# A change to a kernel

A Trainium2 kernel in raw Bass for eight cores. Each change is traced through the code before it is run; then its result is given, and at the end why.

## The inputs

From the reference program:

~~~python
D_MODEL = 1024
BATCH = 16
SEQ = 2048
DEPTH = 2
DEC_BATCH = 128
DEC_SEQ = 8
PAST_LEN = 16384
PAGE_SIZE = 128
N_HEADS = 8
N_KV_HEADS = 2
HEAD_DIM = 64
GQA_GROUP = N_HEADS // N_KV_HEADS
ATTN_WIDTH = N_HEADS * HEAD_DIM
KV_WIDTH = N_KV_HEADS * HEAD_DIM
POOL_WINDOWS = (2, 4, 8, 16)
POOL_WIDTH = D_MODEL - ATTN_WIDTH
POOL_GROUP = POOL_WIDTH // len(POOL_WINDOWS)
POOL_HIST = max(POOL_WINDOWS) - 1
MIX_WIDTH = ATTN_WIDTH + POOL_WIDTH
IN_WIDTH = ATTN_WIDTH + 2 * KV_WIDTH + POOL_WIDTH
WINDOW = 128
BLOCK = WINDOW
ROT_DIM = HEAD_DIM // 4
ROPE_THETA = 500000.0
D_FF = 4 * D_MODEL
N_META = 16
RMS_EPS = 1e-5
kernel_name = "hymba_pool_swa_sink_hybrid_step"
def setup_inputs(seed: int = 0) -> dict:
    key = jax.random.key(seed)
    ks = jax.random.split(key, 17)
    n = lambda k, s, sc=1.0: jax.random.normal(k, s, jnp.float32) * sc
    return {
        "x_prompt": n(ks[0], (BATCH, SEQ, D_MODEL)),
        "x_sample": n(ks[1], (DEC_BATCH, DEC_SEQ, D_MODEL)),
        "cache_k": n(ks[2], (DEPTH, DEC_BATCH, WINDOW, N_KV_HEADS, HEAD_DIM)),
        "cache_v": n(ks[3], (DEPTH, DEC_BATCH, WINDOW, N_KV_HEADS, HEAD_DIM)),
        "state_pool": n(ks[4], (DEPTH, DEC_BATCH, POOL_HIST, POOL_WIDTH)),
        "meta_tokens": n(ks[5], (N_META, D_MODEL)),
        "ln1": 1.0 + n(ks[6], (DEPTH, D_MODEL), 0.02),
        "w_in": n(ks[7], (DEPTH, D_MODEL, IN_WIDTH), D_MODEL ** -0.5),
        "attn_sinks": n(ks[8], (DEPTH, N_HEADS), 0.5),
        "pool_w": n(ks[9], (DEPTH, len(POOL_WINDOWS), POOL_GROUP, POOL_GROUP), POOL_GROUP ** -0.5),
        "pool_scale": 1.0 + n(ks[10], (DEPTH, POOL_WIDTH), 0.1),
        "w_out": n(ks[11], (DEPTH, MIX_WIDTH, D_MODEL), MIX_WIDTH ** -0.5),
        "ln2": 1.0 + n(ks[12], (DEPTH, D_MODEL), 0.02),
        "w_up": n(ks[13], (DEPTH, D_MODEL, D_FF), D_MODEL ** -0.5),
        "w_down": n(ks[14], (DEPTH, D_FF, D_MODEL), D_FF ** -0.5),
        "ln_f": 1.0 + n(ks[15], (D_MODEL,), 0.02),
    }
~~~

## The kernel

This version passes the check below. Parts that the changes do not touch are left out, as marked.

~~~python
import contextlib
import numpy as np
import ml_dtypes
import concourse.bass as bass
import concourse.mybir as mybir
from concourse.bass_utils import run_bass_kernel_spmd
F32 = mybir.dt.float32
BF16 = mybir.dt.bfloat16
AF = mybir.ActivationFunctionType
ALU = mybir.AluOpType
AX = mybir.AxisListType
D = 1024
L = 2
NCORES = 8
SEQ = 2048
PAST = 16384
NEG = -30000.0
SCALE = 0.125
EPS = 1e-5
WINS = (2, 4, 8, 16)
NTOK = 16 + 2 * SEQ + 128
NH = 3
WR = 4
NP = 16
GROUPS = [
# ... lines 26 to 29 left out
AHEAD = 4.0
START = """
# ... lines 32 to 39 left out
UPB, DNB, ATB = (0, 1), (2, 3), (4, 5, 6, 7)
def _bf(a):
    return np.asarray(a, dtype=np.float32).astype(ml_dtypes.bfloat16)
# ... lines 43 to 84 left out
    def __init__(self, bank, k):
        self.bank, self.k = bank, k
class Tile:
    def __init__(self, n, g, kind, seq, r, col, kb):
        self.n, self.g, self.kind, self.seq, self.r, self.col, self.kb = n, g, kind, seq, r, col, kb
        self.l = g.l
        self.kv_only = kind == "M" and g.l == 1
        self.rope = 0 if kind == "M" else 17 if kind == "S" else 1 + r
        self.mask = 2 if kind == "M" else 1 if r == 0 else 0
        self.out = kind == "S" or (kind == "P" and r == 15)
        self.par = n % 2
        self.ring = 5 if kind == "M" else 6 if kind == "S" else None
        self.width = 16 if kind == "M" else 128
class Run:
    def __init__(self, seq, col, n, off, hist, tok, last):
        self.seq, self.col, self.n, self.off, self.hist, self.tok, self.last = seq, col, n, off, hist, tok, last
class Group:
    def __init__(self, i, l, m):
        self.i, self.l, self.m = i, l, m
        self.tiles, self.runs, self.blocks = [], [], []
        self.sample = None
        self.n = 0
        self.c0 = 16 if l == 1 and m == 0 else 0
        self.slot = i % NH
class Plan:
    def __init__(self):
        self.groups, self.tiles = [], []
# ... lines 112 to 119 left out
        self.use, self.end, self.steps = {}, {}, []
# ... lines 121 to 126 left out
    def add_group(self, l, m):
# ... lines 128 to 131 left out
        for s in GROUPS[l][m]:
            if s == "M":
                self.tile(g, "M", None, None, 0, 0)
                meta = True
                g.n = 16
            elif s == "S":
                g.sample = self.tile(g, "S", None, None, g.n, None)
                g.runs.append(Run("S", g.n, 128, None, None, 16 + 2 * SEQ, True))
                g.n += 128
            else:
# ... lines 142 to 144 left out
                for r in range(r0, r0 + k):
                    self.tile(g, "P", seq, r, g.n, blk + 1 + r - r0)
# ... lines 147 to 152 left out
    def tile(self, g, kind, seq, r, col, kb):
        t = Tile(len(self.tiles), g, kind, seq, r, col, kb)
        if kind == "P":
            t.ring = sum(1 for o in self.tiles if o.kind == "P") % 5
        t.left = next((o for o in self.tiles if o.l == t.l and o.kind == "P" and (o.seq, o.r) == (seq, (r or 0) - 1)), None)
        if kind == "P" and r == 0:
            t.left = next(o for o in self.tiles if o.l == t.l and o.kind == "M")
        self.tiles.append(t)
        g.tiles.append(t)
        return t
# ... lines 163 to 191 left out
    BANKS = {"rs": 1, "u": 1, "qkv": 2, "tr": 1, "trs": 2, "sc": 2, "pt": 1, "pv": 1, "op": 1, "fd": 2, "kc": 1, "ss": 1, "st": 1, "sv": 1, "sa": 1, "mc": 2, "mt": 1, "mv": 1}
    HELD = {"rs": "nx", "sc": "ex", "ss": "se", "mc": "mx"}
    def needs(self, st):
# ... lines 195 to 244 left out
        def after(o, s):
            if o is None:
                return []
            if o.kv_only:
                return [("tr", o)] if s[0] != "qkv" else [("qkv", o)]
            if o.kind == "S" and s[0] not in ("qkv",):
                return [("trs", o)] if s[0] == "tr" else [("sa", o, 3)]
            if o.kind == "M" and s[0] in ("sc", "ex", "nm", "pt", "pv"):
                return [({"sc": "mc", "ex": "mx", "nm": "mn", "pt": "mt", "pv": "mv"}[s[0]], o)]
            return [(s[0], o) + s[1:]]
# ... lines 255 to 291 left out
        T = st[2]
# ... lines 293 to 312 left out
        last = 0
# ... lines 314 to 349 left out
    def bank(self, b):
        self.nuse[b] += 1
        return Use(b, self.nuse[b] - 1)
    def choose(self, k, own=False):
        n = self.BANKS.get(k, 0)
        idle = [b for b in self.idle if b in ATB or own]
# ... lines 356 to 365 left out
    def first(self, st):
        return st[0] not in ("up", "dn") and (self.owner(st) == 0 or st == ("rs", self.groups[1], 1)) and ("up", 0) not in self.end
    def alone(self, st):
        return (st[1], st[2]) in ((self.groups[0], 1), (self.groups[-1], 3))
# ... lines 370 to 391 left out
        elif k in self.BANKS and st not in self.use:
# ... lines 393 to 423 left out
    def ready(self, st):
        when = self.could(st)
        return when is not None and when <= max(self.clock[self.cost(st)[0][0]], self.clock["pe"]) + 0.1
    def fill(self, slot):
        more = True
        while more:
# ... lines 430 to 442 left out
    def named(self, word):
        k, *at = word.split(".")
        at = [int(x) for x in at]
        if k in ("sq", "rs", "nx", "u", "w", "ws", "me", "ms", "op"):
            return (k, self.groups[at[0]], *at[1:])
        return (k, *at) if k in ("fd", "ps") else (k, self.tiles[at[0]], *at[1:])
    def start(self):
        for word in START.split():
            st = self.named(word)
            self.todo.remove(next(x for x in self.todo if x[2] == st))
            assert self.could(st) is not None, word
            self.put(st)
# ... lines 455 to 470 left out
    def owner(self, st):
        if st[0] == "ps":
            return 0
        if st[0] == "fd":
            return 0 if st[1] == 0 else len(GROUPS[0])
        return st[1].i if st[0] in ("sq", "rs", "nx", "u", "w", "ws", "me", "ms", "op") else st[1].g.i
# ... lines 477 to 509 left out
    def end_up(self, u):
        self.put(("up", u))
    def end_dn(self, s):
        self.put(("dn", s))
# ... lines 514 to 598 left out
def cast_in(i, q):
    return i <= stored_in(q)
def stored_in(q):
    return 1 + q % 2
def build_program():
    nc = bass.Bass("TRN2", target_bir_lowering=False)
    dt_in = lambda n, s, d=F32: nc.dram_tensor(n, list(s), d, kind="ExternalInput").ap()
    dt_out = lambda n, s: nc.dram_tensor(n, list(s), F32, kind="ExternalOutput").ap()
    dt_tmp = lambda n, s, d: nc.dram_tensor(n, list(s), d, kind="Internal").ap()
# ... lines 608 to 638 left out
    STEPS, groups, use = plan.steps, plan.groups, plan.use
    first_group = {0: groups[0], 1: groups[len(GROUPS[0])]}
    alone_norms = [(groups[0], 1), (groups[-1], 3)]
    stack = contextlib.ExitStack()
    def sb(name, shape, dt=F32):
        return stack.enter_context(nc.sbuf_tensor("s_" + name, list(shape), dt))
    def sbn(name, n, shape, dt=F32):
        return [sb("%s%d" % (name, i), shape, dt) for i in range(n)]
    def sem(name):
        return stack.enter_context(nc.semaphore(name))
    h_t = sbn("h", NH, [128, 8, 512])
# ... lines 650 to 659 left out
    onef_t = sb("onef", [128, 128])
    masks_t = sb("masks", [128, 6, 256], BF16)
    rope_t = sb("rope", [128, 18, 32])
    gain_t = sb("gain", [128, 5, 8])
# ... lines 664 to 670 left out
    sq_t = sbn("sq", 2, [128, 512])
    acc_t = sb("acc", [128, 512])
# ... lines 673 to 698 left out
    ps_all = stack.enter_context(nc.psum_tensor("ps_all", [128, 8, 512], F32))
    ps_t = [ps_all[:, i, :] for i in range(8)]
# ... lines 701 to 704 left out
    def P_of(t):
        return P_other if t.g.i == 0 and t.n % 2 else P_t[:]
    def qk_of(t):
        return qk_other if t.g.i == 0 and t.n % 2 else qk_t[:]
    qS_t = P_t[0:64, 4:8, :].rearrange("p h s -> p (h s)")
    kcT_t = PT_t[0:64, 4:8, :, :].rearrange("p h f t -> p (h f t)").rearrange("p (j k t) -> p j k t", j=4, k=2)
    FULL = [sem("full%d" % b) for b in range(8)]
    FREE = [sem("free%d" % b) for b in range(8)]
    D_H = [sem("d_h%d" % i) for i in range(NH)]
    D_H0 = [sem("d_h_first%d" % i) for i in range(4)]
    D_WUP = [sem("d_wup%d" % i) for i in range(WR)]
    D_WDN = [sem("d_wdn%d" % i) for i in range(WR)]
    C_WUP = [sem("c_wup%d" % i) for i in range(WR)]
    C_WDN = [sem("c_wdn%d" % i) for i in range(WR)]
    D_SUP = [sem("d_upstore%d" % i) for i in range(WR)]
    D_SDN = [sem("d_dnstore%d" % i) for i in range(WR)]
    D_CVT = [sem("d_cvt%d" % i) for i in range(2)]
    D_WIN = [[sem("d_win%d_%d" % (l, i)) for i in range(3)] for l in range(L)]
    D_WOUT = [sem("d_wout%d" % l) for l in range(L)]
    D_PW, D_ID, D_ONES, D_MASK, D_SMASK = sem("d_pw"), sem("d_ident"), sem("d_ones"), sem("d_masks"), sem("d_smasks")
    D_ROPE, D_PSC, D_SINK, D_GAIN, D_RC, D_SINKC = sem("d_rope"), sem("d_pscale"), sem("d_sinkb"), sem("d_gain"), sem("d_rcount"), sem("d_sinkc")
    D_KC = [sem("d_kc%d" % i) for i in range(2)]
    D_VC = [sem("d_vc%d" % i) for i in range(2)]
    D_HIST, D_NPS, D_NPP, D_KVF, D_OUT = sem("d_hist"), sem("d_nps"), sem("d_npp"), sem("d_kvf"), sem("d_out")
    A_SQ, A_LN, A_R, A_RL = sem("a_square"), sem("a_ln"), sem("a_rstd"), sem("a_relu")
    A_QK, A_SNK, A_SSNK, A_KVF = sem("a_qk_copied"), sem("a_sink_exp"), sem("a_s_sink_exp"), sem("a_kvf")
    V_X, V_RT, V_D, V_TM, V_KF, V_KP = sem("v_normed"), sem("v_ropet"), sem("v_pooled"), sem("v_meta_mean"), sem("v_kf"), sem("v_key_left")
    V_KM, V_KB, A_KT = sem("v_meta_keys"), sem("v_key_block"), sem("a_keys")
    V_MAX, V_NEG, V_SNK, V_DEN, V_RCP, V_P = sem("v_max"), sem("v_neg"), sem("v_sink"), sem("v_den"), sem("v_rcp"), sem("v_P")
    V_SMAX, V_SNEG, V_SSNK, V_SDEN, V_SRCP = sem("v_s_max"), sem("v_s_neg"), sem("v_s_sink"), sem("v_s_den"), sem("v_s_rcp")
    V_MSK, V_SMSK, V_SM = sem("v_mask"), sem("v_s_mask"), sem("v_s_m")
    V_NSINK, V_MMAX, V_MNEG, V_MSHIFT, V_MSUM = sem("v_neg_sink"), sem("v_meta_max"), sem("v_meta_neg"), sem("v_meta_shifted"), sem("v_meta_sum")
    V_MDEN, V_MRCP, V_MP, A_MSNK = sem("v_meta_den"), sem("v_meta_rcp"), sem("v_meta_P"), sem("a_meta_sink_exp")
    V_INIT, V_PW, V_ONES, E_SQ = sem("v_init"), sem("v_pw"), sem("v_ones"), sem("pe_summed")
    P_SUM, P_LO, P_C, P_W, P_INIT = sem("p_sum"), sem("p_lo"), sem("p_chain"), sem("p_window"), sem("p_init")
    def cvt_done(e, i):
        e.wait_ge(D_CVT[i % 2], 16 * (i // 2 + 1))
    def landed_up(p):
        return (C_WUP if cast_in(p // NP, p % NP) else D_WUP)[p % WR]
    def landed_dn(p):
        return (C_WDN if cast_in(p // NP, p % NP) else D_WDN)[p % WR]
    converts = [(win_d[:, k:k + 2], w_in[1, :, k:k + 2]) for k in range(0, 8, 2)]
    converts += [(wout_d[:, k:k + 2], w_out[1, :, k:k + 2]) for k in range(0, 8, 2)]
    for p_ in range(NP):
        converts.append((up_d[1, p_], w_up[1, p_]))
        converts.append((dn_d[1, p_], w_dn[1, p_]))
    def pooled_norms(g, w):
        return sum(1 for o in plan.norms[:g.norm[w]] if o not in alone_norms)
    def s_index(t, T):
        return 4 * t.l + T
    def norm_x(g):
        return x_t[g.i % 2]
    def x_done(e, g, w, k):
        if k < 7:
            e.wait_ge(V_X, 7 * g.norm[w] + k + 1)
        else:
            u = use["rs", g, w][0]
            e.wait_ge(FREE[u.bank], u.k + 1)
# ... lines 763 to 768 left out
    def ordinal(*st):
        return nth[st]
    def pe_program(pe):
        def claim(u):
            if u.k:
                pe.wait_ge(FREE[u.bank], u.k)
        def free(u):
            pe.wait_ge(FREE[u.bank], u.k + 1)
        def up(U):
# ... lines 778 to 783 left out
            for k in range(8):
                if U % 32 == 0:
                    x_done(pe, g, 2, k)
                r = pe.matmul(ps_t[u.bank][:, 0:g.n - g.c0], lhsT=wup_t[p % WR][:, k, (i % 2) * 128:(i % 2) * 128 + 128],
                              rhs=x[:, k, g.c0:g.n], start=(k == 0), stop=(k == 7))
            r.then_inc(FULL[u.bank], 1)
        def dn(S):
            g, c, p = groups[S // 32], S % 8, S // 2
            u = use["dn", S][0]
            if S % 2 == 0:
                pe.wait_ge(landed_dn(p), plan.dma["wd", p])
            if c == 0:
                for i in (6, 7):
                    free(use["up", S + i][0])
            claim(u)
            for fc in range(8):
                r = pe.matmul(ps_t[u.bank][:, 0:g.n - g.c0], lhsT=wdn_t[p % WR][:, fc, (c % 2) * 128:(c % 2) * 128 + 128],
                              rhs=aT_t[S // 8 % 2][:, fc, 0:g.n - g.c0], start=(fc == 0), stop=(fc == 7))
            r.then_inc(FULL[u.bank], 1)
        def sums(g, w, c):
            u, m = use["rs", g, w][0], g.norm[w]
            if c == 0:
                claim(u)
                pe.wait_ge(V_ONES, 1)
            pe.wait_ge(A_SQ, 8 * m + c + 1)
            r = pe.matmul(ps_t[u.bank][:, 0:g.n], lhsT=onef_t[:], rhs=sq_t[c % 2][:, 0:g.n], start=(c == 0), stop=(c == 7))
            r.then_inc(E_SQ if c < 7 else FULL[u.bank], 1)
        def rs(g, w):
            u = use["rs", g, w][0]
            pe.wait_ge(P_LO, pooled_norms(g, w) + 1)
            if pooled_norms(g, w) == 0:
                pe.wait_ge(D_ONES, 16)
            claim(u)
            pe.matmul(ps_t[u.bank][:, 0:g.n], lhsT=ones_t[:], rhs=hi_t[:, 0:g.n], start=True, stop=False)
            pe.matmul(ps_t[u.bank][:, 0:g.n], lhsT=ones_t[:], rhs=lo_t[:, 0:g.n], start=False, stop=True).then_inc(FULL[u.bank], 1)
        def uproj(g, f):
            u = use["u", g, f][0]
            if g.m == 0 and f == 0:
                pe.wait_ge(D_WIN[g.l][2], 16)
            x_done(pe, g, 1, 7)
            claim(u)
            for k in range(8):
                r = pe.matmul(ps_t[u.bank][:, 0:g.n], lhsT=win_t[:, k, 768 + f * 128:896 + f * 128], rhs=norm_x(g)[:, k, 0:g.n], start=(k == 0), stop=(k == 7))
            r.then_inc(FULL[u.bank], 1)
        def qkv(t):
            g = t.g
            for u, c0, c1 in ((use["qkv", t][0], 0, 512), (use["qkv", t][1], 512, 768)):
                claim(u)
                for k in range(8):
                    if t is g.tiles[0] and c0 == 0:
                        x_done(pe, g, 1, k)
                        if g.m == 0 and k % 4 == 0:
                            pe.wait_ge(D_WIN[g.l][k // 4], 16)
                    r = pe.matmul(ps_t[u.bank][:, 0:c1 - c0], lhsT=norm_x(g)[:, k, t.col:t.col + 128], rhs=win_t[:, k, c0:c1], start=(k == 0), stop=(k == 7))
                r.then_inc(FULL[u.bank], 1)
        def tr(t):
            u = use["tr", t][0]
            if t is plan.tiles[0]:
                pe.wait_ge(D_ID, 16)
            free(use["qkv", t][1])
            claim(u)
            out = ps_t[u.bank].bitcast(BF16)
            for c in range(5):
                r = pe.transpose(out=out[:, c * 128:(c + 1) * 128], in_=qk_of(t)[:, c * 128:(c + 1) * 128], identity=ident_t[:])
            r.then_inc(FULL[u.bank], 1)
        def trs(t):
            ua, ub = use["trs", t]
            free(use["qkv", t][1])
            claim(ua)
            out = ps_t[ua.bank].bitcast(BF16)
            for hh in range(8):
                r = pe.transpose(out=out[0:64, hh * 128:(hh + 1) * 128], in_=qk_t[:, hh * 64:(hh + 1) * 64], identity=ident_t[:])
            r.then_inc(FULL[ua.bank], 1)
            claim(ub)
            out = ps_t[ub.bank].bitcast(BF16)
            pe.transpose(out=out[0:64, 0:128], in_=qk_t[:, 512:576], identity=ident_t[:])
            pe.transpose(out=out[0:64, 128:256], in_=qk_t[:, 576:640], identity=ident_t[:]).then_inc(FULL[ub.bank], 1)
# ... lines 861 to 880 left out
        def ptr(t, h):
            u = use["pt", t, h][0]
            pe.wait_ge(V_P, ordinal("nm", t, h) + 1)
            claim(u)
            out = ps_t[u.bank].bitcast(BF16)
            for h4 in range(4):
                for hf in range(2):
                    c = (h4 * 2 + hf) * 128
                    r = pe.transpose(out=out[:, c:c + 128], in_=P_of(t)[:, h * 4 + h4, hf * 128:(hf + 1) * 128], identity=ident_t[:])
            r.then_inc(FULL[u.bank], 1)
# ... lines 891 to 904 left out
        def meta_ptr(t):
            u = use["mt", t][0]
            pe.wait_ge(V_MP, 1)
            claim(u)
            out = ps_t[u.bank].bitcast(BF16)
            for hh in range(8):
                r = pe.transpose(out=out[0:16, hh * 128:(hh + 1) * 128], in_=P_meta[:, hh, :], identity=ident_t[:])
            r.then_inc(FULL[u.bank], 1)
        def meta_pv(t):
            u = use["mv", t][0]
            free(use["mt", t][0])
            claim(u)
            for kv in range(2):
                r = pe.matmul(ps_t[u.bank][kv * 64:(kv + 1) * 64, 0:64].rearrange("p (c t) -> p c t", c=4), lhsT=v_t[t.ring][0:16, kv * 64:(kv + 1) * 64],
                              rhs=PT_meta[0:16].rearrange("p (c k) t -> p k c t", k=2)[:, kv], start=True, stop=True, tile_position=(0, kv * 64))
            r.then_inc(FULL[u.bank], 1)
        def values(t):
            return v_t[t.left.ring], v_t[t.ring]
        def pv(t):
            u = use["pv", t][0]
            for h in range(2):
                free(use["pt", t, h][0])
            claim(u)
            for hf, v in enumerate(values(t)):
                for kv in range(2):
                    r = pe.matmul(ps_t[u.bank][kv * 64:(kv + 1) * 64, :].rearrange("p (c t) -> p c t", c=4), lhsT=v[:, kv * 64:(kv + 1) * 64],
                                  rhs=PT_t[:].rearrange("p (c k) f t -> p k f c t", k=2)[:, kv, hf], start=(hf == 0), stop=(hf == 1),
                                  tile_position=(0, kv * 64))
            r.then_inc(FULL[u.bank], 1)
# ... lines 934 to 953 left out
        def fold(l, f):
            if f == 0:
                pe.wait_ge(D_WOUT[l], 16)
                pe.wait_ge(V_PW, 4 * (l + 1))
            for hf, u in enumerate(use["fd", l, f]):
                claim(u)
                pe.matmul(ps_t[u.bank], lhsT=pw_t[:, f, :], rhs=wout_t[:, 4 + f, hf * 512:(hf + 1) * 512], start=True, stop=True).then_inc(FULL[u.bank], 1)
        def kc(t, T):
            u = use["kc", t, T][0]
            pe.wait_ge(D_KC[T % 2], 16 * (s_index(t, T) // 2 + 1))
            claim(u)
            out = ps_t[u.bank].bitcast(BF16)
            for j_ in range(4):
                for kv in range(2):
                    c = (j_ * 2 + kv) * 128
                    r = pe.transpose(out=out[0:64, c:c + 128], in_=kc_t[T % 2][:, j_, kv * 64:(kv + 1) * 64], identity=ident_t[:])
            r.then_inc(FULL[u.bank], 1)
# ... lines 971 to 985 left out
        def st(t, T):
            u = use["st", t, T][0]
            free(use["ss", t, T][0])
            claim(u)
            out = ps_t[u.bank].bitcast(BF16)
            for kv in range(2):
                for hf in range(2):
                    c = (kv * 2 + hf) * 128
                    r = pe.transpose(out=out[:, c:c + 128], in_=P_t[:, (T % 2) * 2 + kv, hf * 128:(hf + 1) * 128], identity=ident_t[:])
            r.then_inc(FULL[u.bank], 1)
# ... lines 996 to 1009 left out
        def sa(t, T):
            u = use["sa", t, T][0]
            free(use["sv", t, T][0])
            claim(u)
            pe.transpose(out=ps_t[u.bank].bitcast(BF16)[:, 0:128], in_=a_t[:, (T % 2) * 128:(T % 2) * 128 + 128], identity=ident_t[:]).then_inc(FULL[u.bank], 1)
# ... lines 1015 to 1058 left out
    def act_program(act):
        def copy(out, in_):
            return act.activation(out=out, in_=in_, func=AF.Copy)
        def filled(u):
            act.wait_ge(FULL[u.bank], u.k + 1)
        def freed(u):
            act.wait_ge(FREE[u.bank], u.k + 1)
        def square(g, w, c):
            m = g.norm[w]
            if w == 1 and g.i == 0 and c % 2 == 0:
                act.wait_ge(D_H0[c // 2], 32 * len(g.runs))
            elif w == 1 and c == 0:
                act.wait_ge(D_H[g.slot], g.h_in)
            elif w == 2:
                freed(use["op", g, c][0])
            elif w == 3:
                freed(use["dn", 32 * g.i + 24 + c][0])
            q = pooled_norms(g, w)
            if (g, w) in alone_norms:
                d = alone_norms.index((g, w))
                if c >= 2:
                    act.wait_ge(E_SQ, 7 * d + c - 1)
                elif m:
                    act.wait_ge(P_SUM, 7 * q)
            elif c >= 2:
                act.wait_ge(P_SUM, 7 * q + max(1, c - 2))
            elif q:
                act.wait_ge(P_SUM, 7 * q - 1 + c)
            act.activation(out=sq_t[c % 2][:, 0:g.n], in_=h_t[g.slot][:, c, 0:g.n], func=AF.Square).then_inc(A_SQ, 1)
        def rstd(g, w):
            u, m = use["rs", g, w][0], g.norm[w]
            filled(u)
            r = ps_t[u.bank][:, 0:g.n]
            act.activation(out=r, in_=r, func=AF.Ln, bias=eps_t[:, 0:1], scale=1.0 / D).then_inc(A_LN, 1)
            act.wait_ge(A_LN, m + 1)
            act.activation(out=r, in_=r, func=AF.Exp, scale=-0.5).then_inc(A_R, 1)
        def uproj(g, f):
            u = use["u", g, f][0]
            filled(u)
            o = ("w", g, f - 1) if f else ("w", groups[g.i - 1], 3) if g.i else None
            if o:
                act.wait_ge(V_D, plan.nw[o] + 1)
            else:
                act.wait_ge(P_INIT, 2)
            for run in g.runs:
                src = ps_t[u.bank][:, run.col:run.col + run.n]
                if run.seq == "S":
                    if g.l == 1 and f == 0:
                        act.wait_ge(D_NPS, 16)
                    r = copy(us_t[:, f, 240:368].rearrange("p (i s) -> p s i", s=16), src.rearrange("p (s i) -> p s i", s=16))
                else:
                    r = copy(ux_t[:, run.off + 16:run.off + 16 + run.n], src)
            r.then_inc(FREE[u.bank], 1)
        def qkv(t):
            u0, u1 = use["qkv", t]
            filled(u0)
            copy(qk_of(t)[:, 0:512], ps_t[u0.bank])
            filled(u1)
            copy(qk_of(t)[:, 512:640], ps_t[u1.bank][:, 0:128])
            if t.out:
                if t.o > 1:
                    act.wait_ge(D_KVF, t.kvf_before)
                copy(kvf_t[:], ps_t[u1.bank][:, 0:256]).then_inc(A_KVF, 1)
            copy(v_t[t.ring][:], ps_t[u1.bank][:, 128:256]).then_inc(A_QK, 1)
        def tr(t):
            if t.kv_only:
                return
            u = use["tr", t][0]
            if t.kind == "M":
                act.wait_ge(V_KM, 1)
            else:
                if copied[t.n]:
                    act.wait_ge(V_KB, sum(copied[:t.n + 1]))
                filled(u)
                copy(kT_t[:, t.kb, :], ps_t[u.bank].bitcast(BF16)[:, 512:640]).then_inc(A_KT, 1)
            copy(qT_t[t.par][:].rearrange("p c t -> p (c t)"), ps_t[u.bank].bitcast(BF16)[:, 0:512]).then_inc(FREE[u.bank], 1)
        def exps(t, h):
            sT = st_t[t.par]
# ... lines 1137 to 1143 left out
            for c2 in range(2):
                for kv, u in enumerate(use["sc", t, h]):
# ... lines 1146 to 1148 left out
                    if c2 == 1:
                        r.then_inc(FREE[u.bank], 1)
            act.activation(out=sT[:, 40 + h * 4:44 + h * 4], in_=sT[:, 32 + h * 4:36 + h * 4], func=AF.Exp).then_inc(A_SNK, 1)
        def pT(t):
            u = use["pt", t, 0][0]
            filled(u)
            copy(PT_t[:, 0:4, :, :].rearrange("p h f t -> p (h f t)"), ps_t[u.bank].bitcast(BF16)).then_inc(FREE[u.bank], 1)
        def pv(t):
            u = use["pv", t][0]
            filled(u)
            copy(mix_t[:, 0:4, t.col:t.col + 128], ps_t[u.bank].rearrange("p (c t) -> p c t", c=4)).then_inc(FREE[u.bank], 1)
        def meta_exps(t):
            sT = st_t[t.par]
            act.wait_ge(V_MSHIFT, 2)
            for kv, u in enumerate(use["mc", t]):
                act.activation(out=P_meta.rearrange("p (c k) s -> p k c s", k=2)[:, kv], in_=ps_t[u.bank][:, 0:64].rearrange("p (c k) -> p c k", c=4),
                               func=AF.Exp).then_inc(FREE[u.bank], 1)
            act.activation(out=sT[:, 40:48], in_=sT[:, 32:40], func=AF.Exp).then_inc(A_MSNK, 1)
        def meta_pT(t):
            u = use["mt", t][0]
            filled(u)
            copy(PT_meta[0:16], ps_t[u.bank].bitcast(BF16)[0:16, :].rearrange("p (h t) -> p h t", h=8)[:, :, 0:16]).then_inc(FREE[u.bank], 1)
        def meta_pv(t):
            u = use["mv", t][0]
            filled(u)
            copy(mix_t[:, 0:4, 0:16], ps_t[u.bank][:, 0:64].rearrange("p (c t) -> p c t", c=4)).then_inc(FREE[u.bank], 1)
        def up(U):
            g, i = groups[U // 32], U % 8
            u = use["up", U][0]
            filled(u)
            x = ps_t[u.bank][:, 0:g.n - g.c0]
            act.activation(out=x, in_=x, func=AF.Relu).then_inc(A_RL, 1)
            if i == 0 and U >= 16:
                filled(use["dn", U - 9][0])
            act.wait_ge(A_RL, U + 1)
            act.activation(out=aT_t[U // 8 % 2][:, i, 0:g.n - g.c0], in_=x, func=AF.Square).then_inc(FREE[u.bank], 1)
        def fold(l, f):
            u = use["fd", l, f][0]
            filled(u)
            copy(wout_t[:, 4 + f, 0:512], ps_t[u.bank]).then_inc(FREE[u.bank], 1)
            if l == 0:
                u = use["fd", l, f][1]
                filled(u)
                copy(wout_t[:, 4 + f, 512:1024], ps_t[u.bank]).then_inc(FREE[u.bank], 1)
        def kc(t, T):
            u = use["kc", t, T][0]
            filled(u)
            copy(kcT_t.rearrange("p j k t -> p (j k t)"), ps_t[u.bank].bitcast(BF16)[0:64, :]).then_inc(FREE[u.bank], 1)
        def se(t, T):
            c = s_index(t, T)
            u = use["ss", t, T][0]
            sT = sts_t[T % 2]
            act.wait_ge(V_SSNK, c + 1)
            for kv in range(2):
                r = act.activation(out=P_t[:, (T % 2) * 2 + kv, :], in_=ps_t[u.bank][:, kv * 256:kv * 256 + 256], func=AF.Exp,
                                   bias=sT[:, 4 + kv:5 + kv], scale=SCALE, accum_out=sT[:, 6 + kv:7 + kv])
            r.then_inc(FREE[u.bank], 1)
            act.activation(out=sT[:, 10:12], in_=sT[:, 8:10], func=AF.Exp).then_inc(A_SSNK, 1)
        def st(t, T):
            u = use["st", t, T][0]
            filled(u)
            copy(PT_t[:, (T % 2) * 2:(T % 2) * 2 + 2, :, :].rearrange("p h f t -> p (h f t)"), ps_t[u.bank].bitcast(BF16)[:, 0:512]).then_inc(FREE[u.bank], 1)
        def sa(t, T):
            u = use["sa", t, T][0]
            filled(u)
            dst = mix_t[:, 0:4, t.col + 32 * T:t.col + 32 * T + 32]
            copy(dst.rearrange("p h (j i) -> p h j i", j=4),
                 ps_t[u.bank].bitcast(BF16)[:, 0:128].rearrange("p (j h i) -> p h j i", j=4, h=4)).then_inc(FREE[u.bank], 1)
        act.dma_start(out=ones_t[:], in_=ones_d).then_inc(D_ONES, 16)
        act.dma_start(out=ident_t[:], in_=ident_d).then_inc(D_ID, 16)
        act.dma_start(out=gain_t[:], in_=gain_d).then_inc(D_GAIN, 16)
        act.wait_ge(V_INIT, 1)
        act.activation(out=warm_t[:], in_=eps_t[:], func=AF.Square)
# ... lines 1222 to 1253 left out
            elif k == "st":
                st(s[1], s[2])
            elif k == "sa":
                sa(s[1], s[2])
    def dve_program(dve):
        early_scores = 2 * sum(1 for t in plan.tiles if t.g.i == 0 and t.kind == "P")
        def filled(u):
            dve.wait_ge(FULL[u.bank], u.k + 1)
        def times(out, in_, scalar):
            return dve.tensor_scalar(out=out, in0=in_, scalar1=scalar, scalar2=None, op0=ALU.mult)
        def normed(g, w, c):
            u, m = use["rs", g, w][0], g.norm[w]
            if c == 0:
                dve.wait_ge(A_R, m + 1)
                if m == 0:
                    dve.wait_ge(D_GAIN, 16)
                if w == 1 and g.i >= 2:
                    filled(use["up", 32 * (g.i - 1) - 1][0])
                if w == 2:
                    for b in [use["qkv", t][1] for t in g.tiles] + [use["u", g, f][0] for f in range(4)]:
                        filled(b)
            h = h_t[g.slot][:, c, 0:g.n]
            out = h if w == 3 else norm_x(g)[:, c, 0:g.n]
            i = 4 if w == 3 else 2 * g.l + w - 1
            r = dve.scalar_tensor_tensor(out=out, in0=h, scalar=gain_t[:, i, c:c + 1], in1=ps_t[u.bank][:, 0:g.n], op0=ALU.mult, op1=ALU.mult)
            if c < 7:
                r.then_inc(V_X, 1)
            else:
                r.then_inc(FREE[u.bank], 1)
        def mean(g, f):
            sums = (pa_t, pb_t)[f % 2]
            dve.wait_ge(P_W, plan.nw["w", g, f] + 1)
            if f == 0 and g.i:
                filled(use["op", groups[g.i - 1], 7][0])
            runs = [run for run in g.runs if run.seq != "S"]
            for run in runs:
                o, n, c = run.off + 16, run.n, run.col
                if run.hist == "zero" and g.l == 0:
                    if f == 0:
                        dve.wait_ge(D_RC, 16)
                    dve.tensor_tensor(out=tm_t[:], in0=sums[:, o:o + 16], in1=rc_t[:, f, :], op=ALU.mult).then_inc(V_TM, 1)
                    dve.wait_ge(V_TM, f + 1)
                    dve.tensor_tensor(out=mix_t[:, 4 + f, c:c + 16], in0=tm_t[:], in1=ux_t[:, o:o + 16], op=ALU.subtract)
# ... lines 1297 to 1300 left out
        def mean_s(g, f):
            sums = (pa_t, pb_t)[f % 2]
            dve.wait_ge(P_W, plan.nw["ws", g, f] + 1)
            c = g.sample.col
            dve.scalar_tensor_tensor(out=mix_t[:, 4 + f, c:c + 128].rearrange("p (s i) -> p i s", s=16),
                                     in0=sums[:, 240:368].rearrange("p (i s) -> p i s", s=16), scalar=1.0 / WINS[f],
                                     in1=us_t[:, f, 240:368].rearrange("p (i s) -> p i s", s=16), op0=ALU.mult, op1=ALU.subtract).then_inc(V_D, 1)
        def rope(t):
            u0, u1 = use["qkv", t]
# ... lines 1310 to 1321 left out
            dve.tensor_tensor(out=tA[:], in0=x3[:, :, 0:16], in1=cc, op=ALU.mult)
            dve.tensor_tensor(out=tB[:, :, 0:8], in0=x3[:, :, 8:16], in1=ns, op=ALU.mult).then_inc(V_RT, 1)
            dve.tensor_tensor(out=tB[:, :, 8:16], in0=x3[:, :, 0:8], in1=psn, op=ALU.mult).then_inc(FREE[u0.bank], 1)
            dve.wait_ge(FREE[u0.bank], u0.k + 1)
            dve.tensor_tensor(out=qk_of(t).rearrange("p (h d) -> p h d", h=10)[:, :, 0:16], in0=tA[:], in1=tB[:], op=ALU.add).then_inc(FREE[u1.bank], 1)
# ... lines 1327 to 1351 left out
        def keys_s(t):
            ua, ub = use["trs", t]
            filled(ua)
            src = ps_t[ua.bank].bitcast(BF16)
            for kv in range(2):
                r = dve.tensor_copy(out=qS_t[:, kv * 512:(kv + 1) * 512].rearrange("p (s h i) -> p h s i", s=16, h=4),
                                    in_=src[0:64, :].rearrange("p (h g s i) -> p g h s i", h=4, g=2, s=16)[:, kv])
            r.then_inc(FREE[ua.bank], 1)
            filled(ub)
            dve.tensor_copy(out=kS_t[:].rearrange("p h t -> p (h t)"), in_=ps_t[ub.bank].bitcast(BF16)[0:64, 0:256]).then_inc(FREE[ub.bank], 1)
        def scores(t, h):
# ... lines 1363 to 1379 left out
            dve.wait_ge(V_MAX, 2 * n + 2)
            dve.scalar_tensor_tensor(out=sT[:, 16 + c0:20 + c0], in0=sT[:, c0:c0 + 4], scalar=-SCALE, in1=negsink, op0=ALU.mult, op1=ALU.min).then_inc(V_NEG, 1)
            dve.wait_ge(V_NEG, n + 1)
            dve.tensor_tensor(out=sT[:, 32 + c0:36 + c0], in0=sink, in1=sT[:, 16 + c0:20 + c0], op=ALU.add).then_inc(V_SNK, 1)
        def meta_scores(t):
# ... lines 1385 to 1387 left out
            dve.wait_ge(D_SINK, 16)
            dve.tensor_scalar(out=sinkn_t[:], in0=sinkb_t[:], scalar1=-1.0, scalar2=None, op0=ALU.mult).then_inc(V_NSINK, 1)
            for kv, u in enumerate(us):
                filled(u)
# ... lines 1392 to 1394 left out
            dve.wait_ge(V_NSINK, 1)
            dve.scalar_tensor_tensor(out=sT[:, 16:24], in0=sT[:, 0:8], scalar=-SCALE, in1=negsink, op0=ALU.mult, op1=ALU.min).then_inc(V_MNEG, 1)
            dve.wait_ge(V_MNEG, 1)
            dve.tensor_tensor(out=sT[:, 32:40], in0=sink, in1=sT[:, 16:24], op=ALU.add)
            for kv, u in enumerate(us):
                x = ps_t[u.bank][:, 0:64].rearrange("p (c k) -> p c k", c=4)
                shift = sT[:, 16:24].rearrange("p (c k) -> p k c", k=2)[:, kv].unsqueeze(2).to_broadcast([128, 4, 16])
                dve.scalar_tensor_tensor(out=x, in0=x, scalar=SCALE, in1=shift, op0=ALU.mult, op1=ALU.add).then_inc(V_MSHIFT, 1)
        def meta_normalise(t):
            sT = st_t[t.par]
            dve.wait_ge(A_MSNK, 1)
            for u in use["mc", t]:
                dve.wait_ge(FREE[u.bank], u.k + 1)
            dve.tensor_reduce(out=sT[:, 24:32], in_=P_meta, axis=AX.X, op=ALU.add).then_inc(V_MSUM, 1)
            dve.wait_ge(V_MSUM, 1)
            dve.tensor_tensor(out=sT[:, 48:56], in0=sT[:, 40:48], in1=sT[:, 24:32], op=ALU.add).then_inc(V_MDEN, 1)
            dve.wait_ge(V_MDEN, 1)
            dve.reciprocal(out=sT[:, 56:64], in_=sT[:, 48:56]).then_inc(V_MRCP, 1)
            dve.wait_ge(V_MRCP, 1)
            dve.tensor_tensor(out=P_meta, in0=P_meta, in1=sT[:, 56:64].unsqueeze(2).to_broadcast([128, 8, 16]), op=ALU.mult).then_inc(V_MP, 1)
        def normalise(t, h):
            n = ordinal("nm", t, h)
            sT = st_t[t.par]
            c0 = 4 * h
            dve.wait_ge(A_SNK, ordinal("ex", t, h) + 1)
            dve.tensor_tensor(out=sT[:, 48 + c0:52 + c0], in0=sT[:, 40 + c0:44 + c0], in1=sT[:, 24 + c0:28 + c0], op=ALU.add).then_inc(V_DEN, 1)
            dve.wait_ge(V_DEN, n + 1)
            dve.reciprocal(out=sT[:, 56 + c0:60 + c0], in_=sT[:, 48 + c0:52 + c0]).then_inc(V_RCP, 1)
            dve.wait_ge(V_RCP, n + 1)
            for hh in range(c0, c0 + 4):
                r = times(P_of(t)[:, hh, :], P_of(t)[:, hh, :], sT[:, 56 + hh:57 + hh])
            r.then_inc(V_P, 1)
        def pT(t):
            u = use["pt", t, 1][0]
            filled(u)
            dve.tensor_copy(out=PT_t[:, 4:8, :, :].rearrange("p h f t -> p (h f t)"), in_=ps_t[u.bank].bitcast(BF16)).then_inc(FREE[u.bank], 1)
        def add_h(g, c, u):
            h = h_t[g.slot][:, c, g.c0:g.n]
            filled(u)
            dve.tensor_tensor(out=h, in0=h, in1=ps_t[u.bank][:, 0:g.n - g.c0], op=ALU.add).then_inc(FREE[u.bank], 1)
        def scale_pool(l):
            dve.wait_ge(D_PW, 16 * (l + 1))
            if l == 0:
                dve.wait_ge(D_PSC, 16)
            for i in range(4):
                times(pw_t[:, i, :], pw_t[:, i, :], pscale_t[:, l * 4 + i:l * 4 + i + 1]).then_inc(V_PW, 1)
        def fold(l, f):
            if l == 0:
                return
            u = use["fd", l, f][1]
            filled(u)
            dve.tensor_copy(out=wout_t[:, 4 + f, 512:1024], in_=ps_t[u.bank]).then_inc(FREE[u.bank], 1)
        def ss(t, T):
# ... lines 1448 to 1459 left out
            dve.wait_ge(V_SMAX, c + 1)
            dve.scalar_tensor_tensor(out=sT[:, 2:4], in0=sT[:, 0:2], scalar=SCALE, in1=sc, op0=ALU.mult, op1=ALU.max).then_inc(V_SM, 1)
            dve.wait_ge(V_SM, c + 1)
            dve.tensor_scalar(out=sT[:, 4:6], in0=sT[:, 2:4], scalar1=-1.0, scalar2=None, op0=ALU.mult).then_inc(V_SNEG, 1)
            dve.wait_ge(V_SNEG, c + 1)
            dve.tensor_tensor(out=sT[:, 8:10], in0=sc, in1=sT[:, 4:6], op=ALU.add).then_inc(V_SSNK, 1)
        def st(t, T):
            c = s_index(t, T)
            sT = sts_t[T % 2]
            dve.wait_ge(A_SSNK, c + 1)
            dve.tensor_tensor(out=sT[:, 12:14], in0=sT[:, 10:12], in1=sT[:, 6:8], op=ALU.add).then_inc(V_SDEN, 1)
            dve.wait_ge(V_SDEN, c + 1)
            dve.reciprocal(out=sT[:, 14:16], in_=sT[:, 12:14]).then_inc(V_SRCP, 1)
        def sv(t, T):
            u = use["sv", t, T][0]
            filled(u)
            dve.wait_ge(V_SRCP, s_index(t, T) + 1)
            dve.tensor_tensor(out=a_t[:, (T % 2) * 128:(T % 2) * 128 + 128].rearrange("p (k d) -> p k d", k=2),
                              in0=ps_t[u.bank][:, 0:128].rearrange("p (k d) -> p k d", k=2),
                              in1=sts_t[T % 2][:, 14:16].unsqueeze(2).to_broadcast([128, 2, 64]), op=ALU.mult).then_inc(FREE[u.bank], 1)
        dve.memset(eps_t[:], EPS).then_inc(V_INIT, 1)
        dve.memset(onef_t[:], 1.0).then_inc(V_ONES, 1)
        dve.wait_ge(V_INIT, 1)
        for s in STEPS:
# ... lines 1484 to 1522 left out
    def pool_program(pool):
        chain = [0]
        def link(op):
            op.then_inc(P_C, 1)
            chain[0] += 1
        def linked():
            pool.wait_ge(P_C, chain[0])
        def add(out, a, b):
            return pool.tensor_tensor(out=out, in0=a, in1=b, op=ALU.add)
        windows = [0]
        first_sample = next(t for t in plan.tiles if t.kind == "S")
        def pooled():
            if windows[0]:
                pool.wait_ge(V_D, windows[0])
        def squares(g, w, c):
            m = g.norm[w]
            q = pooled_norms(g, w)
            if c == 0 or (g, w) in alone_norms:
                return
            pool.wait_ge(A_SQ, 8 * m + c + 1)
            acc = acc_t[:, 0:g.n]
            if c == 1:
                add(acc, sq_t[0][:, 0:g.n], sq_t[1][:, 0:g.n]).then_inc(P_SUM, 1)
            else:
                pool.wait_ge(P_SUM, 7 * q + c - 1)
                add(acc, acc, sq_t[c % 2][:, 0:g.n]).then_inc(P_SUM, 1)
            if c == 7:
                if q:
                    u = use[("rs",) + plan.norms[m - 1]][0]
                    pool.wait_ge(FULL[u.bank], u.k + 1)
                pool.wait_ge(P_SUM, 7 * q + 7)
                link(pool.tensor_copy(out=hi_t[:, 0:g.n], in_=acc))
                linked()
                pool.tensor_tensor(out=lo_t[:, 0:g.n], in0=acc, in1=hi_t[:, 0:g.n], op=ALU.subtract).then_inc(P_LO, 1)
        def double(u, n, f, unit, first, done):
            src = u
            lo = first
            for i in range(f + 1):
                step = unit << i
                lo += step
                dst = (pa_t, pb_t)[i % 2]
                linked()
                op = add(dst[:, lo:n], src[:, lo:n], src[:, lo - step:n - step])
                if i == f:
                    op.then_inc(done, 1)
                else:
                    link(op)
                src = dst
        def window(g, f):
            u = use["u", g, f][0]
            pool.wait_ge(FREE[u.bank], u.k + 1)
            pooled()
            ux = ux_t
            runs = [run for run in g.runs if run.seq != "S"]
            for run in runs:
                src = {"zero": uz_t[:, 1:16], "prev": uh_t[:, f, 1:16], "meta": um_t[:, f, 1:16]}[run.hist]
                link(pool.tensor_copy(out=ux[:, run.off + 1:run.off + 16], in_=src))
                linked()
            for run in runs:
                end = run.off + 16 + run.n
                tail = ux[:, end - 15:end]
                if run.last:
                    if g.l and f == 0:
                        pool.wait_ge(D_NPP, 32)
                    pool.tensor_copy(out=un_t[run.seq][:, f, :], in_=tail)
                else:
                    link(pool.tensor_copy(out=uh_t[:, f, 1:16], in_=tail))
                if run.hist == "zero":
                    link(pool.tensor_copy(out=um_t[:, f, 1:16], in_=ux[:, run.off + 17:run.off + 32]))
            double(ux, runs[-1].off + 16 + runs[-1].n, f, 1, 1, P_W)
            windows[0] += 1
        def window_s(g, f):
            if f == 0:
                pool.wait_ge(D_HIST, 16 * (g.l + 1))
            pooled()
            double(us_t[:, f, :], 368, f, 16, 0, P_W)
            windows[0] += 1
        def load_up(p):
            if p >= WR:
                u = use["up", 2 * (p - WR) + 1][0]
                pool.wait_ge(FULL[u.bank], u.k + 1)
                if ("su", p - WR) in plan.dma:
                    pool.wait_ge(D_SUP[p % WR], plan.dma["su", p - WR])
            pool.dma_start(out=wup_t[p % WR][:].rearrange("p k n -> p (k n)"), in_=w_up[0, p % NP]).then_inc(landed_up(p), 16)
        def load_dn(p):
            if p >= WR:
                u = use["dn", 2 * (p - WR) + 1][0]
                pool.wait_ge(FULL[u.bank], u.k + 1)
                if ("sd", p - WR) in plan.dma:
                    pool.wait_ge(D_SDN[p % WR], plan.dma["sd", p - WR])
            pool.dma_start(out=wdn_t[p % WR][:].rearrange("p k n -> p (k n)"), in_=w_dn[0, p % NP]).then_inc(landed_dn(p), 16)
# ... lines 1614 to 1619 left out
        pool.dma_start(out=win_t[:, :, 768:1280], in_=w_in[0, :, :, 768:1280]).then_inc(D_WIN[0][2], 16)
        pool.wait_ge(P_INIT, 2)
        pool.wait_ge(D_H[groups[1].slot], groups[1].h_in)
        pool.dma_start(out=pw_t[:], in_=pool_w[0]).then_inc(D_PW, 16)
        pool.dma_start(out=wout_t[:], in_=w_out[0]).then_inc(D_WOUT[0], 16)
        for p in range(WR):
            load_up(p)
            load_dn(p)
        for s in STEPS:
            k = s[0]
            if k == "sq":
                squares(s[1], s[2], s[3])
            elif k == "w":
                window(s[1], s[2])
            elif k == "ws":
                window_s(s[1], s[2])
            elif k == "wu" and cast_in(s[1] // NP, s[1] % NP):
                load_up(s[1])
            elif k == "wd" and cast_in(s[1] // NP, s[1] % NP):
                load_dn(s[1])
            elif k == "cvt":
                if s[1] == 0:
                    u = use["fd", 0, 3][1]
                    pool.wait_ge(FULL[u.bank], u.k + 1)
                    pool.dma_start(out=pw_t[:], in_=pool_w[1]).then_inc(D_PW, 16)
# ... lines 1645 to 1657 left out
    def sp_program(sp):
        def load(g, c):
# ... lines 1660 to 1664 left out
            if c == 0:
                for run in g.runs:
                    if g.l == 1:
                        for o in groups[:len(GROUPS[0])]:
                            if any(r.tok < run.tok + run.n and run.tok < r.tok + r.n for r in o.runs):
                                sp.wait_ge(D_H[o.slot], o.h_out)
                if g.h_free:
                    sp.wait_ge(D_H[g.slot], g.h_free)
            src = hm_d if g.l else xT_d
            for run in g.runs:
                sp.dma_start(out=h_t[g.slot][:, c, run.col:run.col + run.n], in_=src[:, c, run.tok:run.tok + run.n]).then_inc(D_H[g.slot] if g.i else D_H0[c // 2], 16)
        def keep(g, c):
            u = use["dn", 32 * g.i + 24 + c][0]
            sp.wait_ge(FREE[u.bank], u.k + 1)
            for run in g.runs:
                sp.dma_start(out=hm_d[:, c, run.tok:run.tok + run.n], in_=h_t[g.slot][:, c, run.col:run.col + run.n]).then_inc(D_H[g.slot], 16)
        def out(g, c):
            x_done(sp, g, 3, c)
            for run in g.runs:
                a = max(run.col, g.c0)
                b, tok = run.col + run.n, run.tok + a - run.col
                sp.dma_start(out=yT_d[:, c - 1:c + 1, tok:tok + b - a], in_=h_t[g.slot][:, c - 1:c + 1, a:b]).then_inc(D_H[g.slot], 16)
        def new_rows(t):
            sp.wait_ge(V_KF, t.o)
            sp.dma_start(out=nkv[t.l, 2 if t.kind == "S" else t.seq], in_=kvf_t[:]).then_inc(D_KVF, 16)
        def load_up(p):
            i, q = p // NP, p % NP
            u = use["up", 2 * (p - WR) + 1][0]
            sp.wait_ge(FULL[u.bank], u.k + 1)
            if ("su", p - WR) in plan.dma:
# ... lines 1695 to 1717 left out
        sp.dma_start(out=rope_t[:], in_=rope_d).then_inc(D_ROPE, 16)
        sp.dma_start(out=masks_t[:, 0:3], in_=masks_d[:, 0:3]).then_inc(D_MASK, 16)
        sp.dma_start(out=sinkb_t[:], in_=sinkb).then_inc(D_SINK, 16)
        sp.dma_start(out=pscale_t[:], in_=pscale).then_inc(D_PSC, 16)
        sp.dma_start(out=rc_t[:], in_=rcount_d).then_inc(D_RC, 16)
        sp.dma_start(out=sinkc_t[:], in_=sinkc).then_inc(D_SINKC, 16)
# ... lines 1724 to 1800 left out
_CACHE = {}
def kernel(x_prompt, x_sample, cache_k, cache_v, state_pool, meta_tokens, ln1, w_in, attn_sinks,
# ... lines 1803 to 1838 left out
    R = res.results
# ... lines 1840 to 1851 left out
~~~

## The check

Each version is built for the chip and then run in the instruction-level simulator with its race detector on. The run must end, and the outputs must be finite and agree with the reference within bounds. A version can fail by a data race, a semaphore race, a deadlock, NaN or inf, wrong values, a read of memory that it has not written, or a refusal by the build. The simulator fills memory that was never written with NaN and refuses most reads of bytes that still belong to an earlier tile. The race detector takes semaphore waits and drains, with what follows from them, as order. Queue order serves between TensorE's matmuls and transposes, except in the row-tile case below; on another engine it does not order a compute instruction's write after an earlier compute instruction's read, whatever the distance. It also counts as data races, when nothing orders them, two engines on one PSUM bank and 32-partition quadrant, reads included; two matmuls from different row tiles of one tiling mode into one bank and quadrant; and two Pool instructions in which different Q7 cores both read or both write the same 16 partitions, the cores being counted from each operand's start partition. A wait on an engine's compute instruction covers its earlier compute instructions. Most reads of SBUF or PSUM bytes last written under another tensor's name are refused, padding included.

## Change 1, to the kernel above

~~~diff
--- before.py
+++ after.py
@@ -727,6 +727,7 @@
     D_VC = [sem("d_vc%d" % i) for i in range(2)]
     D_HIST, D_NPS, D_NPP, D_KVF, D_OUT = sem("d_hist"), sem("d_nps"), sem("d_npp"), sem("d_kvf"), sem("d_out")
     A_SQ, A_LN, A_R, A_RL = sem("a_square"), sem("a_ln"), sem("a_rstd"), sem("a_relu")
+    A_RS, A_HG, P_LAST = sem("a_rstd_copied"), sem("a_gained"), sem("p_last")
     A_QK, A_SNK, A_SSNK, A_KVF = sem("a_qk_copied"), sem("a_sink_exp"), sem("a_s_sink_exp"), sem("a_kvf")
     V_X, V_RT, V_D, V_TM, V_KF, V_KP = sem("v_normed"), sem("v_ropet"), sem("v_pooled"), sem("v_meta_mean"), sem("v_kf"), sem("v_key_left")
     V_KM, V_KB, A_KT = sem("v_meta_keys"), sem("v_key_block"), sem("a_keys")
@@ -802,6 +803,17 @@
             r.then_inc(FULL[u.bank], 1)
         def sums(g, w, c):
             u, m = use["rs", g, w][0], g.norm[w]
+            if w == 3:
+                if c == 7:
+                    claim(u)
+                    out = ps_t[u.bank][:, 0:g.n]
+                    pe.wait_ge(A_SQ, 8 * m + 7)
+                    pe.matmul(out, lhsT=onef_t[:], rhs=sq_t[0][:, 0:g.n], start=True, stop=False)
+                    pe.wait_ge(P_SUM, 7 * pooled_norms(g, w) + 5)
+                    pe.matmul(out, lhsT=onef_t[:], rhs=acc_t[:, 0:g.n], start=False, stop=False)
+                    pe.wait_ge(A_SQ, 8 * m + 8)
+                    pe.matmul(out, lhsT=onef_t[:], rhs=sq_t[1][:, 0:g.n], start=False, stop=True).then_inc(FULL[u.bank], 1)
+                return
             if c == 0:
                 claim(u)
                 pe.wait_ge(V_ONES, 1)
@@ -1074,17 +1086,17 @@
             elif w == 3:
                 freed(use["dn", 32 * g.i + 24 + c][0])
             q = pooled_norms(g, w)
-            if (g, w) in alone_norms:
-                d = alone_norms.index((g, w))
+            if m == 0:
                 if c >= 2:
-                    act.wait_ge(E_SQ, 7 * d + c - 1)
-                elif m:
-                    act.wait_ge(P_SUM, 7 * q)
+                    act.wait_ge(E_SQ, c - 1)
             elif c >= 2:
                 act.wait_ge(P_SUM, 7 * q + max(1, c - 2))
             elif q:
                 act.wait_ge(P_SUM, 7 * q - 1 + c)
             act.activation(out=sq_t[c % 2][:, 0:g.n], in_=h_t[g.slot][:, c, 0:g.n], func=AF.Square).then_inc(A_SQ, 1)
+            if g is groups[-1] and w == 3 and c >= 6:
+                act.wait_ge(A_SQ, 8 * m + c + 1)
+                act.activation(out=h_t[g.slot][:, c, 0:g.n], in_=h_t[g.slot][:, c, 0:g.n], func=AF.Copy, scale=gain_t[:, 4, c:c + 1]).then_inc(A_HG, 1)
         def rstd(g, w):
             u, m = use["rs", g, w][0], g.norm[w]
             filled(u)
@@ -1092,6 +1104,9 @@
             act.activation(out=r, in_=r, func=AF.Ln, bias=eps_t[:, 0:1], scale=1.0 / D).then_inc(A_LN, 1)
             act.wait_ge(A_LN, m + 1)
             act.activation(out=r, in_=r, func=AF.Exp, scale=-0.5).then_inc(A_R, 1)
+            if g is groups[-1] and w == 3:
+                act.wait_ge(A_R, m + 1)
+                copy(sq_t[0][:, 0:g.n], r).then_inc(A_RS, 1)
         def uproj(g, f):
             u = use["u", g, f][0]
             filled(u)
@@ -1263,6 +1278,8 @@
             return dve.tensor_scalar(out=out, in0=in_, scalar1=scalar, scalar2=None, op0=ALU.mult)
         def normed(g, w, c):
             u, m = use["rs", g, w][0], g.norm[w]
+            if g is groups[-1] and w == 3 and c >= 6:
+                return
             if c == 0:
                 dve.wait_ge(A_R, m + 1)
                 if m == 0:
@@ -1537,7 +1554,8 @@
         def squares(g, w, c):
             m = g.norm[w]
             q = pooled_norms(g, w)
-            if c == 0 or (g, w) in alone_norms:
+            last = g is groups[-1] and w == 3
+            if c == 0 or m == 0 or last and c > 5:
                 return
             pool.wait_ge(A_SQ, 8 * m + c + 1)
             acc = acc_t[:, 0:g.n]
@@ -1554,6 +1572,11 @@
                 link(pool.tensor_copy(out=hi_t[:, 0:g.n], in_=acc))
                 linked()
                 pool.tensor_tensor(out=lo_t[:, 0:g.n], in0=acc, in1=hi_t[:, 0:g.n], op=ALU.subtract).then_inc(P_LO, 1)
+        def last_normed(g, c):
+            pool.wait_ge(A_RS, 1)
+            pool.wait_ge(A_HG, 2)
+            h = h_t[g.slot][:, c, 0:g.n]
+            pool.tensor_tensor(out=h, in0=h, in1=sq_t[0][:, 0:g.n], op=ALU.mult).then_inc(P_LAST, 1)
         def double(u, n, f, unit, first, done):
             src = u
             lo = first
@@ -1629,6 +1652,8 @@
             k = s[0]
             if k == "sq":
                 squares(s[1], s[2], s[3])
+            elif k == "nx" and s[1] is groups[-1] and s[2] == 3 and s[3] >= 6:
+                last_normed(s[1], s[3])
             elif k == "w":
                 window(s[1], s[2])
             elif k == "ws":
@@ -1679,7 +1704,10 @@
             for run in g.runs:
                 sp.dma_start(out=hm_d[:, c, run.tok:run.tok + run.n], in_=h_t[g.slot][:, c, run.col:run.col + run.n]).then_inc(D_H[g.slot], 16)
         def out(g, c):
-            x_done(sp, g, 3, c)
+            if g is groups[-1] and c == 7:
+                sp.wait_ge(P_LAST, 2)
+            else:
+                x_done(sp, g, 3, c)
             for run in g.runs:
                 a = max(run.col, g.c0)
                 b, tok = run.col + run.n, run.tok + a - run.col
~~~

### Trace

1. Hunks in order.
 - (a) New semaphores A_RS, A_HG, P_LAST.
 - (b) PE `sums`: for w == 3 it acts only at c == 7, with three fp32 matmuls into the rs bank from sq_t[0], acc_t and sq_t[1].
 - (c) ACT `square`: the E_SQ path is kept for m == 0 only and the last norm uses the P_SUM waits. For the last norm at c 6 and 7 it adds an in-place scaling of h by `gain_t[:, 4, c:c + 1]`, A_HG +1.
 - (d) ACT `rstd`: for the last norm, a copy of the rs bank into sq_t[0], A_RS +1.
 - (e) DVE `normed`: returns at c >= 6 of the last norm.
 - (f) Pool `squares`: now runs c = 1..5 of the last norm into acc_t, P_SUM.
 - (g) Pool `last_normed`: h chunk times sq_t[0], P_LAST +1.
 - (h) Pool dispatch of nx steps 6 and 7.
 - (i) SP `out`: at c == 7 waits P_LAST >= 2.

2. Hunk (a). Three names, each a fresh semaphore. A_RS is incremented once, A_HG twice (c = 6, 7), P_LAST twice. The waits are `A_RS, 1`, `A_HG, 2` and `P_LAST, 2`. All targets equal the totals, and each semaphore has one incrementing engine.

3. P_SUM counting for (b), (c) and (f). Let q be the pooled norms before the last one. `alone_norms` still holds both pairs, so q does not count the last norm. Each pooled norm gives 7 increments (c = 1..7), so P_SUM stands at 7q when the last norm begins. Pool gives 7q+1 at c = 1, 7q+2 at c = 2, and 7q+5 at c = 5. At c = 5 its own wait is `7 * q + c - 1` = 7q+4, met by c = 4. The early `return` for c > 5 means no hi/lo and no P_LO increment. Only `rs` would wait for P_LO, with `pooled_norms + 1`; whether `rs` is dispatched for this norm lies in left-out PE lines, unchanged by the diff, and the norm already had no P_LO before.

4. Do the squares overwrite a buffer still being read? At c = 0, the wait is 7q-1, the previous norm's add at c = 6 that read sq_t[0]. At c = 1, it is 7q, the add at c = 7 that read sq_t[1]. At c = 2, it is 7q+1, the add that read both. At c = 4, 7q+2 covers the add at c = 2. At c = 6, 7q+4 covers the add at c = 4 (sq_t[0]). At c = 7, 7q+5 covers the add at c = 5 (sq_t[1]). After c = 6 and 7 Pool reads neither until `last_normed`. No overlap.

5. Is acc_t free when Pool writes it at c = 1? The previous norm's last reader is the lo_t subtract, with P_LO. That norm's matmul waits for P_LO, its bank is filled, normalised and freed, and the square of w == 3 does `freed(use["dn", 32 * g.i + 24 + c][0])`. Pool then waits for A_SQ of that square. The chain through P_LO, FULL, A_R, FREE and A_SQ closes it.

6. PE at c == 7: `wait_ge(A_SQ, 8 * m + 7)` covers squares 0..6, so sq_t[0] holds chunk 6. P_SUM 7q+5 makes acc_t the sum of chunks 0..5. A_SQ 8m+8 gives chunk 7 in sq_t[1]. Together all eight chunks enter once. start is True, False, False and only the third matmul increments FULL. V_ONES was awaited by the first norm on this queue. `claim(u)` waits `FREE >= u.k`, with the same value as before.

7. Can these waits form a cycle? ACT c = 7 needs Pool c = 5, which needs A_SQ 8m+6 from ACT c = 5, earlier on ACT. PE waits on ACT c = 6, Pool c = 5 and ACT c = 7. None of these waits on the PE sum, so there is no cycle in the printed waits.

8. E_SQ: the last norm no longer increments it, since `sums` returns for w == 3. ACT's remaining waits have m == 0, c = 2..7, values 1..6, against 7 increments from the first norm. Consistent.

9. In-place gain on ACT. `act.wait_ge(A_SQ, 8 * m + c + 1)` orders the write of h chunk c behind the square that read it. The last DVE writer was `add_h`, covered by `freed(...)`. gain_t was loaded under D_GAIN, awaited by DVE at m == 0 long before the `add_h` that ACT waits for, so it is visible. The operands are a [128, n] fp32 tile and a [128, 1] fp32 scale in SBUF; the ScalarE affine allows a per-partition pointer scale. No refusal by the builder can be read off here. DVE `normed` touches chunks 0..5 only, so these bytes are disjoint from its work.

10. `rstd` on the last norm. ACT issues
`act.activation(out=r, in_=r, func=AF.Exp, scale=-0.5).then_inc(A_R, 1)`
then `act.wait_ge(A_R, m + 1)` and `copy(sq_t[0][:, 0:g.n], r).then_inc(A_RS, 1)`.
The write of sq_t[0] follows `filled(u)`, which covers the PE reads, and the Pool reader of chunk 4 was covered in step 4. The SBUF side is ordered. The PSUM side: the copy reads columns 0:g.n of the rs bank on all 128 partitions, at any time after A_R reaches m+1. Does another engine use that bank in the same period?

11. DVE `normed` for c = 0 of the same norm does `dve.wait_ge(A_R, m + 1)`. Its other waits at c == 0 do not apply: m is not 0, w is 3. It then runs `scalar_tensor_tensor(..., in1=ps_t[u.bank][:, 0:g.n], ...)`, reading the same bank and all four quadrants. ACT's copy and DVE's read are thus released by the same increment. Ordering ACT's copy first would need a DVE wait on A_RS or a later ACT increment; the only wait on A_RS in the diff is in Pool `last_normed`. Ordering DVE first would need ACT to wait on V_X of this norm between the Exp and the copy; ACT's only wait there is A_R. The DVE dispatch lines are left out but unchanged, and A_RS is a new name, so they cannot wait on it.

12. Does being two reads excuse it? The Trainium skill's page "PSUM — Partial Sum Buffer" states that two engines on one bank and quadrant at once raise a collision, ScalarE read with VectorE read included. The check counts reads too. Before the change ACT's last access to this bank was the Exp itself, which A_R covered; the added copy lies behind that signal. The pair is unordered on every schedule.

13. Remaining places. `last_normed` waits A_RS and A_HG 2, so Pool reads the finished sq_t[0] and both scaled chunks, all in SBUF. Chunks 6 and 7 are disjoint outputs, and every operand starts at partition 0, so each Q7 core keeps its own partitions. `out` at c == 5 waits V_X 7m+6, and DVE's c = 0..5 gives exactly six increments. At c == 7 P_LAST 2 covers both chunks. The rs bank is never freed for this norm; the printed waits for it (`x_done` with k == 7) are bypassed by `out`. Whether left-out tail lines wait on it cannot be seen.

14. Weighing. The sums, values and semaphore totals come out right, and no printed wait is unreachable. The one fault is ACT's copy of the rstd bank against DVE's reads from c = 0 on, both released by A_R = m+1 with nothing between them. The forecast is a data race reported as a PSUM bank conflict near the end of the kernel.

Verdict before the run: it fails with a data race (chance of passing: 4 in 100).

### Result

The version failed with a data race.

~~~text
PsumBankConflict: PSUM bank conflict (core 0): DVE READ(ps_all) and the earlier Activation READ(ps_all) both use PSUM bank 4, partitions 0-31, and nothing orders them: the earlier instruction is Activation instruction #2869 and engine DVE is only synchronized with Activation instructions through #2868.
Prior Instruction I-24217 : ACT Activation out=[dt.float32@s_sq0_set:[[512, 128], [1, 384]]] in=[dt.float32@ps_all_set+2048:[[4096, 128], [1, 384]], 0, 1, 0] func=ActivationFunctionType.Copy  update:S[a_rstd_copied]++1
Current Instruction I-29881 : DVE TensorScalarPtr out=[dt.float32@s_h2_set:[[4096, 128], [1, 384]]] in=[dt.float32@s_h2_set:[[4096, 128], [1, 384]], dt.float32@s_gain_set+32:[[40, 128], [1, 1]], dt.float32@ps_all_set+2048:[[4096, 128], [1, 384]]] op0=AluOpType.mult reverse0=False op1=AluOpType.mult reverse1=False apply_transpose=False is_tensor_scalar_addr=False is_scalar_tensor_tensor=True is_tensor_tensor_scan=False negate_second_output=False  update:S[v_normed]++1
~~~

## Trying a fix

Steps 10 to 12 found this. The Activation Copy #2869 reads `ps_all_set+2048`, bank 4, and updates `a_rstd_copied`; the DVE TensorScalarPtr is `normed`, synchronized only through #2868, the Exp behind `A_R`. DVE needs the copy's own count, `A_RS`, before its first read.

~~~diff
--- before.py
+++ after.py
@@ -1283,4 +1283,6 @@
             if c == 0:
                 dve.wait_ge(A_R, m + 1)
+                if g is groups[-1] and w == 3:
+                    dve.wait_ge(A_RS, 1)
                 if m == 0:
                     dve.wait_ge(D_GAIN, 16)
~~~

`A_RS` reaches 1 only when the copy completes, so all six DVE reads of bank 4 follow it. The copy waits for `FULL` and `A_R`, never for DVE's `normed` of this norm, so the new wait closes no cycle, and the total of `A_RS` stays 1. No space is added. What remains is a second fault hidden behind the first, likely only in the left-out dispatch or tail lines, such as a wait on the bank's `FREE`, which DVE no longer raises for this norm. Chance of passing: 85 in 100.

The patched version passed the check.

The run confirms that waiting for `A_RS` removes the bank conflict and that no further fault showed in the simulator; it was not run on a chip. The patch cures the fault with the one missing order and keeps the whole change. It gives up only the overlap of the copy with DVE's first reads. The possible wait on the bank's `FREE` was a guess at left-out lines, and the pass shows no failure from it.

## Why change 1 failed

The deciding rule is in the check and in the Trainium skill's page on PSUM: accesses by two engines to one bank and quadrant must be ordered, reads included. Before the change, ACT's last access to the bank was the Exp, and the wait on its own `A_R` protected DVE's reads.

A chip can be harmed as well: the same page reports measured collisions for ScalarE-read with VectorE-read, with error status 1004 and wrong data. Both streams start on one increment, so overlap is likely (not run on a chip).

The trace in hindsight. The forecast was right, and steps 10 to 12 decided it. The reason step 3 gives for q is not the right one: `plan.norms[:g.norm[w]]` ends before the norm itself, so q would leave the last norm out whether or not `alone_norms` held it. The P_SUM counts of steps 3, 4 and 6, the operand doubt in step 9 and the rs bank left unfreed in step 13 also stand in the patched version, whose pass settles them for the simulator only. Steps 3, 11 and 13 touched left-out dispatch or tail lines and said so. No second fault was named, and none showed once the first was cured.

To carry over. When an engine gains another read of a PSUM bank after the instruction whose semaphore hands that bank to a second engine, check that the second engine waits for the new read too, since two reads of one bank and quadrant collide.
